# A change to a kernel

A Trainium2 kernel in Tile. Each change is traced through the code before it is run; then its result is given, and at the end why.

## The inputs

From the reference program:

~~~python
D_MODEL = 1024
BATCH = 1
SEQ = 256
DEPTH = 2
MEM_LEN = 256
HEAD_DIM = D_MODEL // 16
H_NA = 6
H_DIL = 6
H_MEM = 4
W_NA = H_NA * HEAD_DIM
W_DIL = H_DIL * HEAD_DIM
W_MEM = H_MEM * HEAD_DIM
MIX_WIDTH = W_NA + W_DIL + W_MEM
IN_WIDTH = 3 * W_NA + 3 * W_DIL + W_MEM
GRID_W = 64
NA_KH = 8
NA_KW = 16
NA_QROWS = 2
RPB_H = 2 * NA_KH - 1
RPB_W = 2 * NA_KW - 1
DIL_CFG = ((128, 1), (512, 4), (2048, 16))
DIL_QBLOCK = 128
ROPE_THETA = 10000.0
D_FF = 2816
N_EXPERTS = 8
TOP_K = 2
D_FF_EXPERT = 3584
MOE_BLOCK = 256
N_DENSE = (DEPTH + 1) // 2
N_MOE = DEPTH // 2
RMS_EPS = 1e-6
NEG_INF = -1e30
kernel_name = "hybrid_na_dilated_mem_moe_encoder"
_drawn_inputs = setup_inputs
def setup_inputs(seed: int = 0) -> dict:
    key = jax.random.key(seed)
    ks = jax.random.split(key, 24)
    f32 = jnp.float32
    def nrm(k, shape, scale):
        return jax.random.normal(k, shape, f32) * scale
    def gain(k, shape):
        return 1.0 + 0.05 * jax.random.normal(k, shape, f32)
    return {
        "x": nrm(ks[0], (BATCH, SEQ, D_MODEL), 1.0),
        "mem": nrm(ks[1], (BATCH, MEM_LEN, D_MODEL), 1.0),
        "g_attn": gain(ks[2], (DEPTH, D_MODEL)),
        "w_in": nrm(ks[3], (DEPTH, D_MODEL, IN_WIDTH), D_MODEL ** -0.5),
        "g_qk_na": gain(ks[4], (DEPTH, 2, HEAD_DIM)),
        "rpb_na": nrm(ks[5], (DEPTH, H_NA, RPB_H, RPB_W), 0.1),
        "g_qk_dil": gain(ks[6], (DEPTH, 2, HEAD_DIM)),
        "g_mem": gain(ks[7], (DEPTH, D_MODEL)),
        "w_mem_kv": nrm(ks[8], (DEPTH, D_MODEL, 2 * W_MEM), D_MODEL ** -0.5),
        "g_qk_mem": gain(ks[9], (DEPTH, 2, HEAD_DIM)),
        "g_out": gain(ks[10], (DEPTH, MIX_WIDTH)),
        "w_out": nrm(ks[11], (DEPTH, MIX_WIDTH, D_MODEL), MIX_WIDTH ** -0.5),
        "g_ffn": gain(ks[12], (DEPTH, D_MODEL)),
        "w_gate_dense": nrm(ks[13], (N_DENSE, D_MODEL, D_FF), D_MODEL ** -0.5),
        "w_up_dense": nrm(ks[14], (N_DENSE, D_MODEL, D_FF), D_MODEL ** -0.5),
        "w_down_dense": nrm(ks[15], (N_DENSE, D_FF, D_MODEL), D_FF ** -0.5),
        "w_router": nrm(ks[16], (N_MOE, D_MODEL, N_EXPERTS), D_MODEL ** -0.5),
        "w_gate_moe": nrm(ks[17], (N_MOE, N_EXPERTS, D_MODEL, D_FF_EXPERT), D_MODEL ** -0.5),
        "w_up_moe": nrm(ks[18], (N_MOE, N_EXPERTS, D_MODEL, D_FF_EXPERT), D_MODEL ** -0.5),
        "w_down_moe": nrm(ks[19], (N_MOE, N_EXPERTS, D_FF_EXPERT, D_MODEL), D_FF_EXPERT ** -0.5),
    }
def setup_inputs(seed=0):
    import zlib
    import numpy as np
    out = dict(_drawn_inputs(seed))
    spreads = {}
    factors = {}
    for name, (base, spread) in spreads.items():
        noise = np.random.default_rng([zlib.crc32(name.encode()), seed]).standard_normal(out[name].shape)
        drawn = base * np.exp(spread * noise) if base else spread * noise
        out[name] = __import__('jax').numpy.asarray(drawn.astype(out[name].dtype))
    for name, factor in factors.items():
        out[name] = (out[name] * factor).astype(out[name].dtype)
    return out
~~~

## The kernel

This version passes the check below. Parts that the changes do not touch are left out, as marked.

~~~python
import math
from contextlib import ExitStack
import concourse.bass as bass
import concourse.tile as tile
from concourse import mybir
from concourse._compat import with_exitstack
F32 = mybir.dt.float32
F32R = mybir.dt.float32r
BF16 = mybir.dt.bfloat16
I32 = mybir.dt.int32
AF = mybir.ActivationFunctionType
ALU = mybir.AluOpType
AX = mybir.AxisListType
D = 1024
T = 256
KT = D // 128
NT = T // 128
HD = 64
H_NA, H_DIL, H_MEM = 6, 6, 4
W_NA, W_DIL, W_MEM = H_NA * HD, H_DIL * HD, H_MEM * HD
GRID_W = 64
ROWS = T // GRID_W
NA_KH, NA_KW = 8, 16
RPB_H, RPB_W = 2 * NA_KH - 1, 2 * NA_KW - 1
DFF = 2816
NE = 8
DFE = 3584
EPS = 1e-6
CAP = 128
NEG = -1e30
C_ID, C_MADD, C_ROPE, C_LNC = 0, 128, 192, 448
C_IOTA = C_LNC + 2 * T
C_LT, C_NUM, C_ROWS, C_TRI, C_END = C_IOTA + 128, C_IOTA + 192, C_IOTA + 200, C_IOTA + 206, C_IOTA + 334
@with_exitstack
def encoder_kernel(ctx: ExitStack, tc: tile.TileContext, a: dict, consts: bass.AP, out: bass.AP):
    nc = tc.nc
    PSUM = bass.MemoryType.PSUM
    SPL, AHEAD = 3, 2
    const = ctx.enter_context(tc.tile_pool(name="const", bufs=1, reuse_waits="tile"))
    h = const.tile([128, NT, D], F32, name="h")
    cs = const.tile([128, 128], F32, name="cs")
    ones = const.tile([128, 1], F32, name="ones")
    gt = const.tile([128, 72], F32, name="gt")
    gq8 = const.tile([128, 8], F32, name="gq8")
# ... lines 45 to 47 left out
    G_ATTN, G_MEM, G_OUT, G_FFN, G_NA, G_QM = 0, 16, 32, 48, 64, 68
    groups = []
    raws = [const.tile([128, 2048], F32, name=f"raw{i}") for i in range(3)]
    his = [const.tile([128, 2048], F32R, name=f"whi{i}", tag=f"whi{i}") for i in range(SPL)]
    los = [const.tile([128, 2048], F32R, name=f"wlo{i}", tag=f"wlo{i}") for i in range(SPL)]
    slots, sent = [], [None]
    raw, spl, whole, free, once = {}, {}, list(raws), [], []
    pos_ = {"dma": 0, "split": 0, "use": 0, "end": 1 << 30, "most": 1 << 30}
    def wmat(ap, c0, n, kk=4):
        v = ap.rearrange("(k p) n -> p k n", p=128)
        return [v[:, i:i + kk, c0:c0 + n] for i in range(0, KT, kk)]
    def wrows(ap, k0, k1):
        v = ap.rearrange("(k p) n -> p k n", p=128)
        return [v[:, i:min(i + 2, k1), :] for i in range(k0, k1, 2)]
    def shaped(t, g):
        return t[:, :g.shape[1] * g.shape[2]].rearrange("p (a b) -> p a b", a=g.shape[1])
    def load(dst, src):
        with tc.issue_after(sent[0]) if sent and sent[0] else ExitStack():
            dma = nc.sync.dma_start(dst, src)
        if sent:
            sent[0] = dma.ins
    def halves(t):
        return [t[:, :1024], t[:, 1024:]]
# ... lines 71 to 84 left out
    def issue_split(engine=None):
# ... lines 86 to 88 left out
        slot = (his[i % SPL], los[i % SPL]) if i < n_dense else slots[(i - n_dense) % len(slots)]
        hi, lo = (shaped(x, g) for x in slot)
# ... lines 91 to 98 left out
        if any(t is x for x in once):
# ... lines 100 to 103 left out
        else:
            raw[i] = t
    def next_group(ahead=None):
        i = pos_["use"]
        if ahead is None:
            ahead = AHEAD if i < n_dense else len(slots) - 1
        while pos_["split"] < min(len(groups), i + 1 + ahead, pos_["most"]):
            issue_split()
        pos_["use"] += 1
        return spl.pop(i)
    def more_raw(tag):
        for i in range(2):
            whole.append(const.tile([128, 2048], F32, name=f"raw{tag}{i}", tag=f"{tag}{i}"))
        fill()
    def released(i):
        free.append(raw.pop(i))
        fill()
    O_DIL, O_MEM = 3 * W_NA, 3 * W_NA + 3 * W_DIL
# ... lines 122 to 124 left out
    for l in range(2):
# ... lines 126 to 129 left out
        for c0, n in proj_cols:
# ... lines 131 to 134 left out
        if l == 0:
            groups += wmat(a["w_mem_kv"][1], 0, W_MEM, 8)
            for c0, n in ffn_chunks:
                kk = 8 if n <= 256 else 4
                groups += wmat(a["w_gate_dense"][0], c0, n, kk) + wmat(a["w_up_dense"][0], c0, n, kk)
            groups += wrows(a["w_down_dense"][0], 0, DFF // 128)
    n_dense = len(groups)
    def expert_groups(e, chunks, pairs=False):
        wg, wu = ([v.rearrange("e (k p) n -> p (e k) n", p=128) for v in (a[nm][0, bass.ds(e, 1)],)][0]
                  for nm in ("w_gate_moe", "w_up_moe"))
        wd = a["w_down_moe"][0, bass.ds(e, 1)].rearrange("e (k p) n -> p (e k) n", p=128)
        res = []
        for i, c in enumerate(chunks):
            c0 = c * 512
            ks = range(0, KT, 2)
            order = [(w, k) for k in ks for w in (wg, wu)] if pairs else [(w, k) for w in (wg, wu) for k in ks]
            res += [w[:, k:k + 2, c0:c0 + 512] for w, k in order]
            for b in chunks[max(i - 1, 0):i] + (chunks[-1:] if c == chunks[-1] else []):
                res += [wd[:, k:k + 1, :] for k in range(4 * b, 4 * b + 4)]
        return res
    NCH = DFE // 512
    groups += expert_groups(0, list(range(NCH)))
    def mm3(ps, xs, ws, start, stop):
        (xh, xl), (wh, wl) = xs, ws
        nc.tensor.matmul(ps, xh, wh, start=start, stop=False)
        nc.tensor.matmul(ps, xh, wl, start=False, stop=False)
        return nc.tensor.matmul(ps, xl, wh, start=False, stop=stop).ins
    def rsqrt(pool, dst, src, scale, n):
        shape = [128] + (n if isinstance(n, list) else [n])
        xv, y, t = (pool.tile(shape, F32, name=f"rs_{v}{math.prod(shape)}", tag=f"rs_{v}", bufs=2) for v in "xyt")
        E = nc.vector
        E.tensor_scalar(xv, src, scale, EPS, op0=ALU.mult, op1=ALU.add)
        E.tensor_scalar(y.bitcast(I32), xv.bitcast(I32), -0.5, float(0x5F3759DF), op0=ALU.mult, op1=ALU.add)
        for i in range(3):
            E.tensor_tensor(t, y, y, op=ALU.mult)
            E.scalar_tensor_tensor(t, t, -0.5, xv, op0=ALU.mult, op1=ALU.mult)
            E.scalar_tensor_tensor(dst if i == 2 else y, t, 1.5, y, op0=ALU.add, op1=ALU.mult)
    def row_rstd(pool, dst, src):
        ss = pool.tile([128, NT, 2], F32, name="ss", bufs=2)
        for part in range(4):
            last = square(pool.tile([128, D // 2], F32, name="junk"), ss, src, part)
        rstd_of(pool, dst, ss)
        return last
    def square(junk, ss, src, part):
        q, t = divmod(part, NT)
        return nc.scalar.activation(junk, src[:, t, q * 512:q * 512 + 512], AF.Square, accum_out=ss[:, t, q:q + 1]).ins
    def rstd_of(pool, dst, ss):
        nc.vector.tensor_tensor(ss[:, :, 0], ss[:, :, 0], ss[:, :, 1], op=ALU.add)
        rsqrt(pool, dst, ss[:, :, 0], 1.0 / D, NT)
    def gcol(base, l, k):
        return gt[:, base + 8 * l + k:base + 8 * l + k + 1]
    def dense():
        st = ExitStack()
        with st:
            dp = st.enter_context(tc.tile_pool(name="dense", bufs=1))
            psum = st.enter_context(tc.tile_pool(name="densep", bufs=1, space=PSUM))
            cd = dp.tile([128, C_IOTA - C_MADD], F32, name="cd")
            mh1 = const.tile([128, KT, T], F32R, name="mh1", tag="m0")
            ml1 = const.tile([128, KT, T], F32R, name="ml1", tag="m1")
            vm = [dp.tile([128, NT, W_MEM], F32, name=f"vm{l}") for l in range(2)]
            kmT = [dp.tile([128, 2, T], F32, name=f"kmT{l}") for l in range(2)]
            rs_m = dp.tile([128, NT], F32, name="rs_m")
# ... lines 197 to 201 left out
            warm = dp.tile([128, 1], F32, name="warm")
            nc.scalar.activation(warm, ones, AF.Exp)
            def bank(tag, bufs):
                return psum.tile([128, 512], F32, name=tag, tag=tag, bufs=bufs)
            def acc():
                return bank("acc", 3)
            def sbank():
                return bank("s", 2)
            def tr():
                return bank("tr", 2)
            def transposed(src, dst_h, dst_l, gbase, l):
                for k in range(KT):
                    pt = (sbank if k % 2 else tr)()
                    for t in range(NT):
                        nc.tensor.transpose(pt[:, t * 128:(t + 1) * 128], src[:, t, k * 128:(k + 1) * 128], ident)
                    g = gcol(gbase, l, k)
                    last = nc.scalar.activation(dst_h[:, k, :], pt[:, :T], AF.Copy, scale=g)
                    nc.vector.scalar_tensor_tensor(dst_l[:, k, :], pt[:, :T], g, dst_h[:, k, :].bitcast(F32),
                                                   op0=ALU.mult, op1=ALU.subtract)
                return tc.issue_after(last.ins)
# ... lines 222 to 235 left out
            def head_norm(pool, src, n, between=None):
                v = src.rearrange("p t (h d) -> p t h d", d=HD)
                sq = pool.tile([128, NT, 6, HD], F32, name="hn_sq", tag="hn", bufs=2)[:, :, :n]
                ss = pool.tile([128, NT, 6], F32, name="hn_ss", bufs=2)[:, :, :n]
                rs = pool.tile([128, NT, 6], F32, name="hn_rs", bufs=2)[:, :, :n]
                nc.scalar.activation(sq, v, AF.Square)
                nc.vector.reduce_sum(ss, sq, axis=AX.X)
                rsqrt(pool, rs, ss, 1.0 / HD, [NT, n])
                if between:
                    between()
                nc.vector.tensor_tensor(v, v, rs[:, :, :, None].to_broadcast([128, NT, n, HD]), op=ALU.mult)
            def to_heads(dst, src, c0, scale):
                pt = tr()
                for t in range(NT):
                    nc.tensor.transpose(pt[:, t * 128:(t + 1) * 128], src[:, t, c0:c0 + 128], ident)
                if scale is None:
                    nc.scalar.activation(dst, pt[:, :T], AF.Copy)
                else:
                    nc.scalar.activation(dst, pt[:, :T], AF.Copy, scale=scale)
            def mem_keys(pool, l, xh, xl):
                km = pool.tile([128, NT, W_MEM], F32, name="km", tag="q_mem")
                def done(t, ps):
                    nc.scalar.activation(km[:, t, :], ps[:, :W_MEM], AF.Copy, scale=rs_m[:, t:t + 1])
                project(xh, xl, W_MEM, done)
                head_norm(pool, km, H_MEM)
                return km
            def mem_turn(l, km):
                for j in range(2):
                    to_heads(kmT[l][:, j, :], km, j * 128, gt[:, G_QM + 2 * l + 1:G_QM + 2 * l + 2])
            def mem_values(l, xh, xl):
                def done(t, ps):
                    nc.scalar.activation(vm[l][:, t, :], ps[:, :W_MEM], AF.Copy, scale=rs_m[:, t:t + 1])
                return project(xh, xl, W_MEM, done)
            def attention_layer(l):
                with ExitStack() as sa:
                    ap = sa.enter_context(tc.tile_pool(name=f"attn{l}", bufs=1, reuse_waits="tile"))
                    wk = ap
                    uh = const.tile([128, KT, T], F32R, name="uh", tag="u0")
                    ul = const.tile([128, KT, T], F32R, name="ul", tag="u1")
                    qk_dil = ap.tile([128, NT, 2 * W_DIL], F32, name="qk_dil")
                    qk_na = ap.tile([128, NT, 2 * W_NA], F32, name="qk_na")
                    v_dil = ap.tile([128, NT, W_DIL], F32, name="v_dil")
                    v_na = ap.tile([128, NT, W_NA], F32, name="v_na")
                    qTd = ap.tile([128, 3, T], F32, name="qTd")
                    kTd = ap.tile([128, 3, T], F32, name="kTd")
                    qmT = ap.tile([128, 2, T], F32, name="qmT")
                    rope = ap.tile([128, 2, NT, 2, HD], F32, name="rope")
                    gdil = ap.tile([128, 2, HD], F32, name="gdil")
                    rs_u = ap.tile([128, NT], F32, name="rs_u")
                    rs_o = ap.tile([128, 3, NT], F32, name="rs_o")
                    if l == 0:
                        mt = ap.tile([128, NT, D], F32, name="mt", tag="bias")
                        mh = ap.tile([128, KT, T], F32R, name="mh", tag="oh")
                        ml = ap.tile([128, KT, T], F32R, name="ml", tag="ol")
                        grow = ap.tile([72, 128], F32, name="grow", tag="sq", bufs=3)
# ... lines 291 to 312 left out
                    win = [ap.tile([128, H_NA // 2, span], F32, name=f"win{i}", tag=f"win{i}") for i in range(2)]
# ... lines 314 to 330 left out
                    bias = ap.tile([128, H_NA, 2 + ROWS, GRID_W], F32, name="bias", tag="bias")
# ... lines 332 to 341 left out
                    qT = ap.tile([128, 3, T], F32, name="qT", tag="win0")
                    kT = ap.tile([128, 3, T], F32, name="kT", tag="win1")
                    oh = ap.tile([128, KT, T], F32R, name="oh", tag="oh")
                    ol = ap.tile([128, KT, T], F32R, name="ol", tag="ol")
                    sqs = {}
                    def attend(grp, pr, qT, kT, v, biases):
                        po, pTs = bank("o", 1), []
                        for j in range(2):
# ... lines 350 to 354 left out
                            mn = wk.tile([128, NT], F32, name="mn", bufs=4)
                            ls = wk.tile([128, NT], F32, name="ls", bufs=4)
                            p = wk.tile([128, NT, T], F32, name="p", bufs=3)
# ... lines 358 to 380 left out
                            pT = wk.tile([128, NT, T], F32, name="pT", bufs=2)
# ... lines 382 to 389 left out
                        sq = wk.tile([128, T], F32, name="sq", tag="sq", bufs=3)
# ... lines 391 to 398 left out
                    def group_rstd(grp, width):
                        pss = bank("o", 1)
                        for t in range(NT):
                            nc.tensor.matmul(pss[:, t:t + 1], sqs[grp][:, t * 128:(t + 1) * 128], ones,
                                             start=True, stop=True)
                        rsqrt(wk, rs_o[:, grp, :], pss[:, :NT], 1.0 / width, NT)
                    def out_proj(grp, b0, banks):
                        banks, c0 = list(banks), 0
                        while c0 < D:
# ... lines 408 to 419 left out
                            c0 += n
                    def cols(dst, c0, n):
                        def done(t, ps):
                            nc.scalar.activation(dst[:, t, c0:c0 + n], ps[:, :n], AF.Copy, scale=rs_u[:, t:t + 1])
                        project(uh, ul, n, done)
                    def na_bias(hd):
                        return [bias[:, hd, 2 - 2 * t:2 - 2 * t + ROWS].rearrange("p a b -> p (a b)")
                                for t in range(NT)]
                    def dil_bias(hd):
                        return [lnc[:, t, :] for t in range(NT)]
                    for s in range(2):
                        cols(qk_dil, s * W_DIL, W_DIL)
                        x = qk_dil.rearrange("p t (s h d) -> p t s h d", s=2, d=HD)[:, :, s]
                        def turned():
                            t1 = wk.tile([128, NT, H_DIL, HD], F32, name="rp1", tag="hn", bufs=2)
                            rb = [rope[:, s, :, i, None, :].to_broadcast([128, NT, H_DIL, HD]) for i in range(2)]
                            nc.gpsimd.tensor_tensor(t1, x, rb[1], op=ALU.mult)
                            nc.vector.tensor_tensor(x, x, rb[0], op=ALU.mult)
                            hf = HD // 2
                            nc.vector.tensor_tensor(x[..., :hf], x[..., :hf], t1[..., hf:], op=ALU.add)
                            nc.vector.tensor_tensor(x[..., hf:], x[..., hf:], t1[..., :hf], op=ALU.add)
# ... lines 441 to 453 left out
                    q_mem = ap.tile([128, NT, W_MEM], F32, name="q_mem", tag="q_mem")
# ... lines 455 to 476 left out
            def dense_ffn():
                with ExitStack() as sf:
                    fp = sf.enter_context(tc.tile_pool(name="ffn", bufs=1, reuse_waits="tile"))
                    NF = DFF // 128
                    uh = const.tile([128, KT, T], F32R, name="uh", tag="u0")
                    ul = const.tile([128, KT, T], F32R, name="ul", tag="u1")
                    rs = fp.tile([128, NT], F32, name="rs")
# ... lines 484 to 486 left out
                    hTh = fp.tile([128, NF, T], F32R, name="hTh", tag="hTh")
                    hTl = fp.tile([128, NF, T], F32R, name="hTl", tag="hTl")
                    for c0, n in ffn_chunks:
# ... lines 490 to 492 left out
                        def keep(t, ps):
                            gu.append(ps)
                        project(uh, ul, n, keep)
                        sg = [fp.tile([128, 512], F32, name="sg", bufs=2)[:, :n] for _ in range(NT)]
# ... lines 497 to 500 left out
                        for t in range(NT):
                            hc = fp.tile([128, 512], F32, name="hc", bufs=2)[:, :n]
# ... lines 503 to 529 left out
    def moe():
        with ExitStack() as st:
            mp = st.enter_context(tc.tile_pool(name="moe", bufs=1, reuse_waits="tile"))
            psum = st.enter_context(tc.tile_pool(name="moep", bufs=1, space=PSUM, reuse_waits="tile"))
            for i in range(RAW_MOE):
                whole.append(mp.tile([128, 2048], F32, name=f"rawm{i}"))
# ... lines 536 to 540 left out
            slots.append(halves(const.tile([128, 2048], F32R, name="wlast", tag=f"whi{b}")))
            def tr():
                return psum.tile([128, 512], F32, name="tr", bufs=2)
            def cb():
                return psum.tile([128, 512], F32, name="cb", bufs=2)
            ss = mp.tile([128, NT, 2], F32, name="ss")
            rs = mp.tile([128, NT], F32, name="rs")
            cm = mp.tile([128, C_TRI - C_IOTA], F32, name="cm")
            load(cm, consts[:, C_IOTA:C_TRI])
            tri = mp.tile([128, 128], F32, name="tri", tag="th", bufs=2)
            load(tri, consts[:, C_TRI:])
            hg = mp.tile([128, NT, D], F32, name="hg")
            gf = a["g_ffn"][1]
            load(hg[:, 1, :], bass.AP(tensor=gf.tensor, offset=gf.offset, ap=[[0, 128], [1, D]]))
            wr = mp.tile([128, KT, 32], F32, name="wr", tag="sg", bufs=2)
            padded = nc.gpsimd.memset(wr, 0.0)
            load(wr[:, :, :NE], a["w_router"][0].rearrange("(k p) e -> p k e", p=128))
            acc = mp.tile([128, 2048], F32, name="once")
            free.append(mp.tile([128, 1024], F32, name="rawh"))
# ... lines 560 to 562 left out
            phTs = [mp.tile([128, T], F32R, name=f"phT{i}") for i in range(3)]
            yh = mp.tile([128, 2, 512], F32R, name="yh", tag="yh")
            yl = mp.tile([128, 2, 512], F32R, name="yl", tag="yl")
# ... lines 566 to 568 left out
            whole.append(const.tile([128, 2048], F32, name="rawlast", tag=f"wlo{b}"))
            fill()
            junk = mp.tile([128, 512], F32, name="junk", tag="th", bufs=2)
# ... lines 572 to 578 left out
            hTs = [mp.tile([128, 4, T], F32, name=f"hT{i}", tag=f"x2{i}") for i in range(2)]
            more = psum.tile([128, 2, 512], F32, name="y", bufs=1)
# ... lines 581 to 592 left out
            pl = psum.tile([128, 512], F32, name="gu", bufs=2)
# ... lines 594 to 596 left out
            lgT = mp.tile([128, T], F32, name="lgT", tag="ph")
            def busy(ins, n):
                idle = psum.tile([128, 2, 512], F32, name="y", bufs=1)
                with tc.issue_after(ins):
                    for _ in range(n):
                        nc.tensor.matmul(idle[:, 0, :T], hTs[0][:, 0, :128], hTs[0][:, 0, :], start=True, stop=True)
# ... lines 603 to 606 left out
            lg = mp.tile([128, NT, NE], F32, name="lg")
# ... lines 608 to 612 left out
            first = mp.tile([128, NT, NE], F32, name="first")
            rank0 = mp.tile([128, NT], F32, name="rank0")
            selb0 = mp.tile([128, NT], BF16, name="selb0")
# ... lines 616 to 619 left out
            trib = mp.tile([128, 128], BF16, name="trib", tag="sg", bufs=2)
            oneb = mp.tile([128, 128], BF16, name="oneb", tag="tl", bufs=2)
            nc.vector.tensor_copy(trib, tri)
            nc.vector.memset(oneb, 1.0)
            def places(sel, n):
                pp = tr()
                nc.tensor.matmul(pp[:, 0:n], trib, sel[0], start=True, stop=True)
                nc.tensor.matmul(pp[:, n:2 * n], trib, sel[1], start=True, stop=False)
                nc.tensor.matmul(pp[:, n:2 * n], oneb, sel[0], start=False, stop=True)
                nc.tensor.matmul(pp[:, 2 * n:3 * n], oneb, sel[0], start=True, stop=False)
                return pp, nc.tensor.matmul(pp[:, 2 * n:3 * n], oneb, sel[1], start=False, stop=True)
            pp, placed = places([selb0[:, t:t + 1] for t in range(NT)], 1)
            busy(placed.ins, 1)
            pos0 = mp.tile([128, NT], F32, name="pos0")
            nc.vector.tensor_tensor(pos0, rank0, pp[:, :NT], op=ALU.add)
            regs = mp.tile([128, 2 * NE], I32, name="regs")
            nc.vector.tensor_copy(regs[:, 0:1], pp[:, NT:NT + 1])
            xs = [[mp.tile([128, KT, CAP], F32R, name=f"x{i}{j}", tag=f"x{i}{j}") for j in range(2)] for i in range(3)]
            posS = mp.tile([128, NT, NE], F32, name="posS")
            gateS = mp.tile([128, NT, NE], F32, name="gateS")
            def one_hot(col, io, w=CAP):
                ph = mp.tile([128, NT, CAP], F32, name="ph", tag="ph")
                shape = [128, NT, CAP // w, w]
                nc.vector.tensor_tensor(ph.rearrange("p t (a b) -> p t a b", b=w),
                                        io[:, None, None, :w].to_broadcast(shape),
                                        (pos if col == 0 else posS)[:, :, col:col + 1, None].to_broadcast(shape),
                                        op=ALU.is_equal)
                return ph
            def turn_hot(ph, dst):
                pt = tr()
                for t in range(NT):
                    nc.tensor.transpose(pt[:, t * 128:(t + 1) * 128], ph[:, t, :], ident)
                nc.scalar.activation(dst, pt[:, :T], AF.Copy)
            def gather(col, first, slot, bank, between=None):
                io = cm[:, :128]
                if first:
                    io = mp.tile([128, 128], F32, name="io2", tag="eqm")
                    nc.vector.tensor_scalar(io, cm[:, :128], float(first), None, op0=ALU.add)
                at = pos0[:, :, None] if col == 0 else posS[:, :, col:col + 1]
                ph = mp.tile([128, NT, CAP], F32, name="ph", tag="ph")
                for t in range(NT):
                    last = nc.vector.tensor_scalar(ph[:, t, :], io, at[:, t], rs[:, t:t + 1], op0=ALU.is_equal,
                                                   op1=ALU.mult)
                xh, xl = xs[slot]
                for q in range(2):
                    px = bank().rearrange("p (k c) -> p k c", k=4)
                    for k in range(4):
                        kk = q * 4 + k
                        for t in range(NT):
                            nc.tensor.matmul(px[:, k, :], hg[:, t, kk * 128:(kk + 1) * 128], ph[:, t, :],
                                             start=t == 0, stop=t == NT - 1)
                    if between and q == 0:
                        got = between(last.ins)
                    d = xh[:, q * 4:q * 4 + 4, :]
                    nc.scalar.activation(d, px, AF.Copy)
                    nc.vector.tensor_tensor(xl[:, q * 4:q * 4 + 4, :], px, d.bitcast(F32), op=ALU.subtract)
                if slot == 2 or col == 1:
                    turn_hot(one_hot(col, io), phTs[slot])
                return got if between else None
            m1 = mp.tile([128, NT], F32, name="m1")
            gtm = mp.tile([128, NT, NE, NE], F32, name="gtm")
            eqm = mp.tile([128, NT, NE, NE], F32, name="eqm")
            rank = mp.tile([128, NT, NE], F32, name="rank")
            sel = mp.tile([128, NT, NE], F32, name="sel")
            selb = mp.tile([128, NT, NE], BF16, name="selb")
# ... lines 685 to 687 left out
            def choices(ins):
                with tc.issue_after(ins):
                    nc.vector.tensor_tensor(gtm, lj, li, op=ALU.is_gt)
                    nc.vector.tensor_tensor(eqm, lj, li, op=ALU.is_equal)
                    nc.vector.tensor_tensor(eqm, eqm, lt[:, None].to_broadcast([128, NT, NE, NE]), op=ALU.mult)
                    nc.vector.tensor_tensor(gtm, gtm, eqm, op=ALU.add)
                    nc.vector.reduce_sum(rank, gtm, axis=AX.X)
                    nc.vector.tensor_scalar(selb, rank, 1.5, None, op0=ALU.is_lt)
                    nc.vector.tensor_scalar(sel, rank, 1.5, None, op0=ALU.is_lt)
                    nc.vector.reduce_max(m1, lg, axis=AX.X)
                return places([selb[:, t, :] for t in range(NT)], NE)[0]
            pp = gather(0, 0, 0, cb, choices)
            pos = mp.tile([128, NT, NE], F32, name="pos")
            nc.vector.scalar_tensor_tensor(pos.rearrange("p t e -> p (t e)"), sel.rearrange("p t e -> p (t e)"),
                                           -1024.0, pp[:, :2 * NE], op0=ALU.mult, op1=ALU.add)
            cnt = mp.tile([128, NE], F32, name="cnt")
            nc.vector.tensor_copy(cnt, pp[:, 2 * NE:3 * NE])
            gate = mp.tile([128, NT, NE], F32, name="gate")
            gs = mp.tile([128, NT], F32, name="gs")
# ... lines 707 to 714 left out
            nc.vector.tensor_tensor(gate, gate, gs[:, :, None].to_broadcast([128, NT, NE]), op=ALU.mult)
            def take(y):
                for q in range(2):
                    nc.scalar.activation(yh[:, q, :], y[q], AF.Copy)
                for q in range(2):
                    nc.vector.tensor_tensor(yl[:, q, :], y[q], yh[:, q, :].bitcast(F32), op=ALU.subtract)
            def combine(col, slot, bank):
                for q in range(2):
                    for t in range(NT):
                        pc = bank()
                        ts = slice(t * 128, t * 128 + 128)
                        pq = phTs[slot][:, ts]
                        nc.tensor.matmul(pc, pq, yh[:, q, :], start=True, stop=False)
                        nc.tensor.matmul(pc, pq, yl[:, q, :], start=False, stop=True)
                        hv = h[:, t, q * 512:q * 512 + 512]
                        nc.vector.scalar_tensor_tensor(hv, pc, gateS[:, t, col:col + 1], hv, op0=ALU.mult, op1=ALU.add)
            yacc = [once[i].rearrange("p (q n) -> p q n", q=2) for i in range(2)]
            def segment(seg, mode, before, after):
                pos_["end"] = pos_["use"] + 12 * len(seg[2])
                if isinstance(mode, int):
                    small_segment(seg, mode, before, after)
                else:
                    for i in range(pos_["use"], pos_["split"]):
                        if i in raw:
                            released(i)
                    split_segment(seg, mode, before, after)
                while pos_["split"] < min(len(groups), pos_["end"] + len(slots) - 1):
                    issue_split()
                assert pos_["use"] == pos_["end"]
            def small_segment(seg, w, before, after):
# ... lines 745 to 747 left out
                xr = mp.tile([128, KT, 64], F32, name="xr", tag="tl", bufs=2)[:, :, :w]
                for q in range(2):
                    ks = slice(q * 4, q * 4 + 4)
                    nc.gpsimd.tensor_tensor(xr[:, ks, :], xs[slot][0][:, ks, :w].bitcast(F32),
                                            xs[slot][1][:, ks, :w].bitcast(F32), op=ALU.add)
                y = psum.tile([128, 2, 512], F32, name="y", bufs=1)[:, 0, :n]
                for i in range(pos_["use"], pos_["split"]):
                    spl.pop(i)
                def take_raw(many):
                    i = pos_["use"]
                    pos_["use"] += many
                    return list(range(i, i + many)), [shaped(raw[j], groups[j]) for j in range(i, i + many)]
                def gate_up():
                    ps = psum.tile([128, 512], F32, name="gu", bufs=2)[:, :n]
                    for ks in ([0, 1], [2, 3], [4, 5], [6, 7]) if paired[col] else ([0, 1, 2, 3, 4, 5, 6, 7],):
                        taken, v = take_raw(len(ks))
                        half = len(ks) // 2
                        for k in ks:
                            for j in range(ng):
                                m, c0 = j * n // 512, j * n % 512
                                nc.tensor.matmul(ps[j * w:j * w + w, :], xr[:, k, :],
                                                 v[m * half + (k - ks[0]) // 2][:, k % 2, c0:c0 + n],
                                                 start=k == 0, stop=k == KT - 1)
                            if k % 2 and len(ks) == KT:
                                released(taken.pop(0))
                        for i in taken:
                            released(i)
                    t = mp.tile([128, 512], F32, name="sg", bufs=2)[:, :n]
                    nc.scalar.copy(t, ps)
                    return t
                def turn(t):
                    nf = n // 128
                    pt = tr().rearrange("p (f c) -> p f c", f=4)[:, :nf, :]
                    for f in range(nf):
                        nc.tensor.transpose(pt[:, f, :], t[:, f * 128:(f + 1) * 128], ident)
                    s = mp.tile([128, 4, 64], F32, name="hs", tag="th", bufs=2)[:, :nf, :]
                    nc.scalar.activation(s, pt[:, :, :64], AF.Silu)
                    nc.vector.tensor_tensor(s, pt[:, :, 64:], s, op=ALU.mult)
                    return [s[:, f % nf, f // nf * w:f // nf * w + w] for f in range(4)]
                def down(s, first, last):
                    for f in range(4):
                        taken, v = take_raw(1)
                        for j in range(ng):
                            nc.tensor.matmul(y[j * w:j * w + w, :], s[f], v[0][:, 0, j * n:j * n + n],
                                             start=first and f == 0, stop=last and f == 3)
                        released(taken[0])
                s = None
                for c in chunks:
                    t = gate_up()
                    for col_, slot_, v in before[chunks.index(c):][:1]:
                        if v:
                            take(v)
                        combine(col_, slot_, cb)
                    if c == 0:
                        turn_hot(one_hot(col, cm[:, :128], w), phTs[slot])
                    if s is not None:
                        down(s, c == chunks[1], False)
                    s = turn(t)
                    if c == chunks[-1]:
                        for g in after:
                            gather(*g, cb)
                        pos_["split"] = pos_["end"]
                down(s, len(chunks) == 1, True)
                rows = [cm[:, 198 + ng + j:199 + ng + j] for j in range(ng)]
                hi, lo = ([v.rearrange("p q c -> p (q c)")[:, j * n:j * n + n] for j in range(ng)] for v in (yh, yl))
                for j in range(ng):
                    nc.scalar.activation(hi[j], y, AF.Copy, scale=rows[j])
                for j in range(ng):
                    nc.vector.scalar_tensor_tensor(lo[j], y, rows[j], hi[j].bitcast(F32), op0=ALU.mult,
                                                   op1=ALU.subtract)
            def split_segment(seg, mode, before, after):
                col, slot, chunks, final = seg
                tiles = [slot, 2] if mode == "two" else [slot]
                bank = tr if mode == "two" else cb
                if mode == "two" and col != 1:
                    gather(col, CAP, 2, bank)
                y0 = psum.tile([128, 2, 512], F32, name="y", bufs=1)
                y = [[y0[:, q, :] for q in range(2)]]
                if mode == "two":
                    y.append([cb() for _ in range(2)])
                def turn(hc):
                    pt = tr().rearrange("p (f c) -> p f c", f=4)
                    for f in range(4):
                        nc.tensor.transpose(pt[:, f, :], hc[:, f * 128:(f + 1) * 128], ident)
                    th = mp.tile([128, 4, 128], F32R, name="th", bufs=2)
                    tl = mp.tile([128, 4, 128], F32R, name="tl", bufs=2)
                    nc.scalar.activation(th, pt, AF.Copy)
                    nc.vector.tensor_tensor(tl, pt, th.bitcast(F32), op=ALU.subtract)
                    return th, tl
                def gate_up():
                    hcs = [mp.tile([128, 512], F32, name="sg", bufs=2) for _ in tiles]
                    ps = {}
                    def part(m, kg, i, w):
                        if i == 0 and kg == 0:
                            ps[m] = [psum.tile([128, 512], F32, name="gu", bufs=2) for _ in tiles]
                        x = xs[tiles[i]]
                        for k in range(2):
                            kk = kg * 2 + k
                            mm3(ps[m][i], (x[0][:, kk, :], x[1][:, kk, :]), (w[0][:, k, :], w[1][:, k, :]),
                                kk == 0, kk == KT - 1)
                        if kg == 3 and m == 0:
                            nc.scalar.activation(hcs[i], ps[m][i], AF.Silu)
                        elif kg == 3:
                            nc.vector.tensor_tensor(hcs[i], ps[m][i], hcs[i], op=ALU.mult)
                    if mode == "two":
                        for kg in range(4):
                            w = next_group()
                            for i in range(2):
                                part(0, kg, i, w)
                        ws = [next_group(len(slots) - 1 - kg) for kg in range(4)]
                        for i in range(2):
                            for kg in range(4):
                                part(1, kg, i, ws[kg])
                            if len(chunks) == 1:
                                hcs[i] = turn(hcs[i])
                    else:
                        for gi in range(8):
                            m, kg = (gi % 2, gi // 2) if paired[col] else (gi // 4, gi % 4)
                            part(m, kg, 0, next_group())
                    return hcs
                def down(ths, first, last):
                    for f in range(4):
                        wh, wl = next_group()
                        for i, (th, tl) in enumerate(ths):
                            for q in range(2):
                                sl = slice(q * 512, q * 512 + 512)
                                mm3(y[i][q], (th[:, f, :], tl[:, f, :]), (wh[:, 0, sl], wl[:, 0, sl]),
                                    first and f == 0, last and f == 3)
                ths = None
                for c in chunks:
                    hcs = gate_up()
                    for col_, slot_, v in before[chunks.index(c):][:1]:
                        if v:
                            take(v)
                        combine(col_, slot_, bank)
                    if c == 0 and col != 1:
                        turn_hot(one_hot(col, cm[:, :128]), phTs[slot])
                    if ths is not None:
                        down(ths, c == chunks[1], False)
                    ths = hcs if mode == "two" and len(chunks) == 1 else [turn(hc) for hc in hcs]
                    if c == chunks[-1]:
                        for g in after:
                            gather(*g, bank)
                down(ths, len(chunks) == 1, True)
                for i in reversed(range(len(tiles))):
                    v = y[i]
                    if col == 1:
                        for q in range(2):
                            if chunks[0] == 0:
# ... lines 897 to 913 left out
            rk = mp.tile([128, NE], F32, name="rk")
            perm = mp.tile([128, NE, NE], F32, name="perm", tag="sg", bufs=2)
            srt = mp.tile([128, NT, NE, NE], F32, name="srt", tag="gtm")
            tie = mp.tile([128, NE, NE], F32, name="tie", tag="eqm")
# ... lines 918 to 939 left out
            plan = [((0, 0, every, True), [(2, 0, 1)]),
# ... lines 941 to 953 left out
                    ((3, 1, every, True), [(4, 0, 1)]),
                    ((1, 0, [6], True), []),
                    ((4, 1, every, True), [])]
            for seg, _ in plan[1:]:
                groups.extend(expert_groups(ids[seg[0] - 1], seg[2], paired[seg[0]]))
            before = []
            def states():
                return [dict(raw), dict(spl), list(free), dict(pos_)]
            sent.clear()
            for seg, after in plan:
                saved, left = states(), []
                def arm(mode):
                    for d, v in zip((raw, spl, free, pos_), saved):
                        d.clear()
                        d.extend(v) if isinstance(d, list) else d.update(v)
                    segment(seg, mode, before if seg[3] else [], after)
                    left.append([[(k, id(v)) for k, v in sorted(raw.items())], sorted(spl), [id(v) for v in free],
                                 dict(pos_)])
# ... lines 972 to 974 left out
                def choose(modes):
                    if len(modes) == 1:
                        return arm(modes[0][0])
                    with tc.If(n > modes[0][1]) as br:
                        arm(modes[0][0])
                    with br.Else():
                        choose(modes[1:])
                choose(modes)
                assert all(x == left[0] for x in left), left
                if seg[3]:
                    before = [(*seg[:2], None)] + ([(1, 2, [yacc[1][:, q, :] for q in range(2)])] if col == 1 else [])
            combine(*before[0][:2], cb)
            ov = out.rearrange("b (t p) d -> p (b t) d", p=128)
            for q in range(2):
                for t in range(NT):
                    sl = slice(q * 512, q * 512 + 512)
                    nc.sync.dma_start(ov[:, t, sl], h[:, t, sl])
    RAW_MOE = 3
# ... lines 993 to 995 left out
_INS = ["x", "mem", "g_attn", "w_in", "g_qk_na", "rpb_na", "g_qk_dil", "g_mem", "w_mem_kv", "g_qk_mem",
# ... lines 997 to 1007 left out
    col = p % GRID_W
# ... lines 1009 to 1028 left out
def kernel(**inputs):
# ... lines 1030 to 1036 left out
    for name in _INS:
# ... lines 1038 to 1040 left out
        args[name] = nc.dram_tensor(f"in_{name}_dram", x.shape, _mybir.dt.from_np(x.dtype), kind="ExternalInput").ap()
    cat = [_np.asarray(inputs[nm]).reshape(16, 128) for nm in ("g_attn", "g_mem", "g_out", "g_ffn")]
    for nm in ("g_qk_na", "g_qk_mem"):
        cat.append(_np.tile(_np.asarray(inputs[nm]).reshape(4, HD), (1, 2)))
    arrays["gains_dram"] = _np.ascontiguousarray(_np.concatenate(cat))
    args["gains"] = nc.dram_tensor("gains_dram", (72, 128), F32, kind="ExternalInput").ap()
    arrays["consts_dram"] = _constants()
    consts = nc.dram_tensor("consts_dram", (128, C_END), F32, kind="ExternalInput").ap()
    out = nc.dram_tensor("out_dram", (1, T, D), F32, kind="ExternalOutput").ap()
# ... lines 1050 to 1054 left out
~~~

## The check

Each version is built for the chip and then run in the instruction-level simulator with its race detector on. The run must end, and the outputs must be finite and agree with the reference within bounds. A version can fail by a data race, a semaphore race, a deadlock, NaN or inf, wrong values, a read of memory that it has not written, or a refusal by the build. The simulator fills memory that was never written with NaN and refuses most reads of bytes that still belong to an earlier tile. Tile gives a tile its slot at its first write; tiles of one tag take their slots in the order in which the code first writes them, while other ready work may be reordered; a deadlock over slots is found when the kernel is built.

## Change 1, to the kernel above

~~~diff
--- before.py
+++ after.py
@@ -139,7 +139,7 @@
                 groups += wmat(a["w_gate_dense"][0], c0, n, kk) + wmat(a["w_up_dense"][0], c0, n, kk)
             groups += wrows(a["w_down_dense"][0], 0, DFF // 128)
     n_dense = len(groups)
-    def expert_groups(e, chunks, pairs=False):
+    def expert_groups(e, chunks, pairs=False, by_columns=False):
         wg, wu = ([v.rearrange("e (k p) n -> p (e k) n", p=128) for v in (a[nm][0, bass.ds(e, 1)],)][0]
                   for nm in ("w_gate_moe", "w_up_moe"))
         wd = a["w_down_moe"][0, bass.ds(e, 1)].rearrange("e (k p) n -> p (e k) n", p=128)
@@ -148,9 +148,13 @@
             c0 = c * 512
             ks = range(0, KT, 2)
             order = [(w, k) for k in ks for w in (wg, wu)] if pairs else [(w, k) for w in (wg, wu) for k in ks]
-            res += [w[:, k:k + 2, c0:c0 + 512] for w, k in order]
-            for b in chunks[max(i - 1, 0):i] + (chunks[-1:] if c == chunks[-1] else []):
-                res += [wd[:, k:k + 1, :] for k in range(4 * b, 4 * b + 4)]
+            both = [w[:, k:k + 2, c0:c0 + 512] for w, k in order]
+            before, this = ([wd[:, k:k + 1, :] for k in range(4 * b, 4 * b + 4)] for b in (c - 1, c))
+            last = c == chunks[-1]
+            if by_columns and last:
+                this = [wd[:, 4 * c:4 * c + 4, k:k + 256] for k in range(0, D, 256)]
+                both, before = before, both
+            res += both + (before if i else []) + (this if last else [])
         return res
     NCH = DFE // 512
     groups += expert_groups(0, list(range(NCH)))
@@ -728,6 +732,28 @@
                         nc.tensor.matmul(pc, pq, yl[:, q, :], start=False, stop=True)
                         hv = h[:, t, q * 512:q * 512 + 512]
                         nc.vector.scalar_tensor_tensor(hv, pc, gateS[:, t, col:col + 1], hv, op0=ALU.mult, op1=ALU.add)
+            ov = out.rearrange("b (t p) d -> p (b t) d", p=128)
+            ends = []
+            def finish(c, y):
+                x = xs[c // 2 * 2][c % 2].rearrange("p k c -> p (k c)")
+                hi, lo = x[:, :256], x[:, 256:512]
+                nc.scalar.activation(hi, y, AF.Copy)
+                nc.vector.tensor_tensor(lo, y, hi.bitcast(F32), op=ALU.subtract)
+                ends.append((c, hi, lo))
+                if c:
+                    store(*ends.pop(0))
+                if c == 3:
+                    store(*ends.pop(0))
+            def store(c, hi, lo):
+                col, slot = plan[-1][0][:2]
+                pc = cb()
+                for t in range(NT):
+                    pq, pv = phTs[slot][:, t * 128:t * 128 + 128], pc[:, t * 256:t * 256 + 256]
+                    nc.tensor.matmul(pv, pq, hi, start=True, stop=False)
+                    nc.tensor.matmul(pv, pq, lo, start=False, stop=True)
+                    hv = h[:, t, c * 256:c * 256 + 256]
+                    nc.vector.scalar_tensor_tensor(hv, pv, gateS[:, t, col:col + 1], hv, op0=ALU.mult, op1=ALU.add)
+                    nc.sync.dma_start(ov[:, t, c * 256:c * 256 + 256], hv)
             yacc = [once[i].rearrange("p (q n) -> p q n", q=2) for i in range(2)]
             def segment(seg, mode, before, after):
                 pos_["end"] = pos_["use"] + 12 * len(seg[2])
@@ -750,6 +776,8 @@
                     ks = slice(q * 4, q * 4 + 4)
                     nc.gpsimd.tensor_tensor(xr[:, ks, :], xs[slot][0][:, ks, :w].bitcast(F32),
                                             xs[slot][1][:, ks, :w].bitcast(F32), op=ALU.add)
+                last_of_all = seg is plan[-1][0]
+                rows = [cm[:, 198 + ng + j:199 + ng + j] for j in range(ng)]
                 y = psum.tile([128, 2, 512], F32, name="y", bufs=1)[:, 0, :n]
                 for i in range(pos_["use"], pos_["split"]):
                     spl.pop(i)
@@ -784,6 +812,22 @@
                     nc.scalar.activation(s, pt[:, :, :64], AF.Silu)
                     nc.vector.tensor_tensor(s, pt[:, :, 64:], s, op=ALU.mult)
                     return [s[:, f % nf, f // nf * w:f // nf * w + w] for f in range(4)]
+                def down_columns(s):
+                    for c in range(4):
+                        taken, v = take_raw(1)
+                        z = psum.tile([128, 512], F32, name="gu", bufs=2)[:, :256]
+                        for f in range(4):
+                            j = f % ng * w
+                            nc.tensor.matmul(z[j:j + w, :], s[f], v[0][:, f, :], start=f < ng, stop=f >= 4 - ng)
+                        released(taken[0])
+                        finish(c, z)
+                def take_parts():
+                    hi, lo = ([v.rearrange("p q c -> p (q c)")[:, j * n:j * n + n] for j in range(ng)] for v in (yh, yl))
+                    for j in range(ng):
+                        nc.scalar.activation(hi[j], y, AF.Copy, scale=rows[j])
+                    for j in range(ng):
+                        nc.vector.scalar_tensor_tensor(lo[j], y, rows[j], hi[j].bitcast(F32), op0=ALU.mult,
+                                                       op1=ALU.subtract)
                 def down(s, first, last):
                     for f in range(4):
                         taken, v = take_raw(1)
@@ -793,6 +837,9 @@
                         released(taken[0])
                 s = None
                 for c in chunks:
+                    if last_of_all and c == chunks[-1]:
+                        down(s, c == chunks[1], True)
+                        take_parts()
                     t = gate_up()
                     for col_, slot_, v in before[chunks.index(c):][:1]:
                         if v:
@@ -800,23 +847,22 @@
                         combine(col_, slot_, cb)
                     if c == 0:
                         turn_hot(one_hot(col, cm[:, :128], w), phTs[slot])
-                    if s is not None:
+                    if last_of_all and c == chunks[-1]:
+                        combine(col, slot, cb)
+                    elif s is not None:
                         down(s, c == chunks[1], False)
                     s = turn(t)
                     if c == chunks[-1]:
                         for g in after:
                             gather(*g, cb)
                         pos_["split"] = pos_["end"]
+                if last_of_all:
+                    return down_columns(s)
                 down(s, len(chunks) == 1, True)
-                rows = [cm[:, 198 + ng + j:199 + ng + j] for j in range(ng)]
-                hi, lo = ([v.rearrange("p q c -> p (q c)")[:, j * n:j * n + n] for j in range(ng)] for v in (yh, yl))
-                for j in range(ng):
-                    nc.scalar.activation(hi[j], y, AF.Copy, scale=rows[j])
-                for j in range(ng):
-                    nc.vector.scalar_tensor_tensor(lo[j], y, rows[j], hi[j].bitcast(F32), op0=ALU.mult,
-                                                   op1=ALU.subtract)
+                take_parts()
             def split_segment(seg, mode, before, after):
                 col, slot, chunks, final = seg
+                last_of_all = seg is plan[-1][0]
                 tiles = [slot, 2] if mode == "two" else [slot]
                 bank = tr if mode == "two" else cb
                 if mode == "two" and col != 1:
@@ -875,6 +921,9 @@
                                     first and f == 0, last and f == 3)
                 ths = None
                 for c in chunks:
+                    if last_of_all and c == chunks[-1]:
+                        down(ths, c == chunks[1], True)
+                        take(y[0])
                     hcs = gate_up()
                     for col_, slot_, v in before[chunks.index(c):][:1]:
                         if v:
@@ -882,12 +931,23 @@
                         combine(col_, slot_, bank)
                     if c == 0 and col != 1:
                         turn_hot(one_hot(col, cm[:, :128]), phTs[slot])
-                    if ths is not None:
+                    if last_of_all and c == chunks[-1]:
+                        combine(col, slot, bank)
+                    elif ths is not None:
                         down(ths, c == chunks[1], False)
                     ths = hcs if mode == "two" and len(chunks) == 1 else [turn(hc) for hc in hcs]
                     if c == chunks[-1]:
                         for g in after:
                             gather(*g, bank)
+                if last_of_all:
+                    for c in range(4):
+                        wh, wl = next_group()
+                        zc = psum.tile([128, 512], F32, name="gu", bufs=2)[:, :256]
+                        (th, tl), = ths
+                        for f in range(4):
+                            mm3(zc, (th[:, f, :], tl[:, f, :]), (wh[:, f, :], wl[:, f, :]), f == 0, f == 3)
+                        finish(c, zc)
+                    return
                 down(ths, len(chunks) == 1, True)
                 for i in reversed(range(len(tiles))):
                     v = y[i]
@@ -955,7 +1015,7 @@
                     ((1, 0, [6], True), []),
                     ((4, 1, every, True), [])]
             for seg, _ in plan[1:]:
-                groups.extend(expert_groups(ids[seg[0] - 1], seg[2], paired[seg[0]]))
+                groups.extend(expert_groups(ids[seg[0] - 1], seg[2], paired[seg[0]], seg is plan[-1][0]))
             before = []
             def states():
                 return [dict(raw), dict(spl), list(free), dict(pos_)]
@@ -983,12 +1043,6 @@
                 assert all(x == left[0] for x in left), left
                 if seg[3]:
                     before = [(*seg[:2], None)] + ([(1, 2, [yacc[1][:, q, :] for q in range(2)])] if col == 1 else [])
-            combine(*before[0][:2], cb)
-            ov = out.rearrange("b (t p) d -> p (b t) d", p=128)
-            for q in range(2):
-                for t in range(NT):
-                    sl = slice(q * 512, q * 512 + 512)
-                    nc.sync.dma_start(ov[:, t, sl], h[:, t, sl])
     RAW_MOE = 3
     pos_["most"] = n_dense
     dense()
~~~

### Trace

1. Hunks in order.
- `expert_groups`: new flag `by_columns`; for the last chunk the down weights become four `[128,4,256]` column groups, and the previous chunk's down rows move ahead of gate/up.
- New `ov`, `ends`, `finish`, `store`: write `xs[0][0]`, `xs[0][1]`, `xs[2][0]`, `xs[2][1]` (F32R), take a PSUM tile of tag `cb`, update `h`, DMA to `out`.
- `small_segment`: `last_of_all`; `rows` moved up.
- New `down_columns` (PSUM tag `gu`, tile `z`) and `take_parts` (old tail, writes `yh`, `yl`).
- Small loop: early `down` and `take_parts` before the last `gate_up`; `combine(col, slot, cb)` after it; ends in `down_columns`.
- `split_segment`: same reordering; four `zc` tiles of tag `gu`, `mm3`, `finish`.
- Plan: `by_columns` set for `plan[-1][0]`, which is `(4, 1, every, True)`.
- Final `combine` and the four output DMAs removed.

2. Do the group lists still match their consumers? Without `by_columns`: `both + before + this`, where `before` now uses `c - 1` instead of `chunks[i-1]`. Equal for contiguous chunks; for `[6]`, i = 0 drops `before`. With `by_columns`, c = 6, i = 6: after the swap the sum is 4 down rows of chunk 5, 8 gate/up groups, 4 column groups. The consumers take `down` (4), `gate_up` (8), four column groups (4). Total 8 + 5×12 + 16 = 84 = `12 * len(seg[2])` for seven chunks, so `pos_["use"] == pos_["end"]` holds. Each column group holds 4×256 = 1024 fp32 per partition, the same as `wd[:, k:k + 1, :]` and as `halves`. `every` is defined in left-out lines; seven chunks is taken from `NCH`.

3. Split arm, accumulation in `y`. `down(ths, c == chunks[1], False)` at c = 1 starts with chunk 0; c = 2..5 add chunks 1..4; at c = 6 `down(ths, False, True)` adds chunk 5 and stops. `take(y[0])` reads the finished sum into `yh`, `yl`, and `combine(col, slot, bank)` adds it to `h` through `phTs[1]`, written at c == 0 by `turn_hot`. The `before` combine uses `before[chunks.index(c):][:1]`, at most entries 0 and 1, so its `yh` reads are long done at c = 6. Chunk 6 goes through `zc`: `mm3` over f = 0..3 with start at f == 0 writes all 128 partitions × 256 columns. The contribution splits linearly: chunks 0..5 plus chunk 6. `(th, tl), = ths` needs one tile, so mode "two" would raise at trace time; the modes list is left out and is not guessed at.

4. `finish` and `store` by hand. c = 0: `xs[0][0]`, ends = [0]. c = 1: `xs[0][1]`, store(0). c = 2: `xs[2][0]`, store(1). c = 3: `xs[2][1]`, store(2), store(3); `ends` is empty for the next arm. The segment's own operand is `xs[1]`, untouched, and `after` is `[]`. ScalarE and VectorE write F32R from PSUM as `gather` does into these tiles; `hi` is written before `lo` reads it. In `store`, t = 0 uses columns 0..255 of `pc`, t = 1 columns 256..511. The second `start=True` clears bits of the bank but the first group is already closed, and the Trainium skill, PSUM — Partial Sum Buffer, states that only bits are cleared, not data. VectorE has one PSUM input, `pv`. The matmul for t = 1 and the read for t = 0 share a bank inside one tile, which Tile orders. The DMAs cover t ∈ {0,1} × four column blocks of 256: all of `out`, once per arm, each after its `hv` update. The removed block held no explicit waits; `before` after the last segment is no longer consumed.

5. Slots. `z`/`zc` share name `gu` with `bufs=2`: trip c = 2 needs the slot of c = 0, released after the two reads in `finish(0)`, which depend on c = 0's matmuls and on nothing of a later trip. `pc` rotates over two `cb` slots, each released after two VectorE updates. In the small arm, c = 5's `s` (tag `th`) is consumed by the early `down` before `turn` allocates the next. No cycle appears.

6. Small arm: what are `ng`, `n`, `w`? Their definition is left out. The printed lines bound them: `turn` transposes full 128-partition blocks of `t`, copied from all of `ps`, so ng·w = 128; gate plus up is 1024 columns, so ng·n = 1024. `xr` limits w to 64: (w, ng, n) is (64, 2, 512) or (32, 4, 256). The constants agree: `rows` columns 200, 201 for ng = 2 and 202..205 for ng = 4 fill `C_ROWS` to `C_TRI`.

7. Is all of `z` written before `finish` reads it? w = 64: f = 0, 2 go to partitions 0..63, f = 1, 3 to 64..127, `start=f < 2`, `stop=f >= 2`. w = 32: f = 0..3 go to partitions 0, 32, 64, 96, each with start and stop. All 128 partitions × 256 columns are written. The same page states that groups in different quadrants of one bank are independent and that column tiles may share a bank, so f = 1's start leaves f = 0's bits alone. The stationary `s[f]` is `[128, w]` from partition 0, as in `down`.

8. Are the partial sums added? Partition p = j·w + r of `z` holds the partial of slot r over the f with f % ng = j. `one_hot(col, cm[:, :128], w)` broadcasts `io[:w]` over `CAP // w` blocks, so `phTs[slot]` has a one at every p with p % w equal to the token's place. The matmul in `store` contracts over p and sums the ng partials. In `take_parts` the `rows[j]` mask picks one block because there blocks hold different columns; in `z` they hold the same columns, so no mask is wanted. `v[0][:, f, :]` is row block 4·6 + f, which pairs with `s[f]`.

9. Raw bookkeeping in the small arm. The early `down` takes four groups, each `released`; `down_columns` takes one per trip, four in all, and releases each after its matmuls. The count equals step 2's. `pos_["split"] = pos_["end"]` still runs at the last chunk. `fill` and `issue_split` are left out; group sizes and count are unchanged from the passing order, so the arm states compared by the `assert` follow the same sequence of pops.

10. Reuse of `xs[0]` and `xs[2]` inside the arms. These tiles hold tags `x00`, `x01`, `x20`, `x21`; `hTs` shared `x20`, `x21` earlier and is finished once `gather` into slot 2 for column 1 has written them. `finish` writes under the same tile names, so Tile orders the writes after the reads of the preceding segment `(1, 0, [6])`. No SBUF or PSUM allocation is added.

11. Weighing. No fault follows from the printed lines. The open points are the left-out modes of the last segment (a "two" arm would break the unpacking) and the output DMAs now issued within `tc.If` arms. The riskiest new access is `finish(c, z)` reading all 128 partitions of `z` and summing them unmasked; `j = f % ng * w` with `start=f < ng` covers the partitions, and the repeated one-hot of width `w` sums them. The forecast is a pass.

Verdict before the run: it passes the check (chance of passing: 76 in 100).

### Result

The version passed the check.

## Why change 1 passed

A near version read memory that it had not written, or went out of bounds:

~~~text
RuntimeError: Attempt to read data for psum tensor gu_23370 (id: 1058) accessed memory that's potentially conflicting with
  - gu_23227 (line 793, id: 1050)
~~~

From that version to this one (the hunks that bear on the fault; one other is left out):

~~~diff
--- before.py
+++ after.py
@@ -735,13 +735,9 @@
             ov = out.rearrange("b (t p) d -> p (b t) d", p=128)
             ends = []
-            def finish(c, y, row):
+            def finish(c, y):
                 x = xs[c // 2 * 2][c % 2].rearrange("p k c -> p (k c)")
                 hi, lo = x[:, :256], x[:, 256:512]
-                if row is None:
-                    nc.scalar.activation(hi, y, AF.Copy)
-                    nc.vector.tensor_tensor(lo, y, hi.bitcast(F32), op=ALU.subtract)
-                else:
-                    nc.scalar.activation(hi, y, AF.Copy, scale=row)
-                    nc.vector.scalar_tensor_tensor(lo, y, row, hi.bitcast(F32), op0=ALU.mult, op1=ALU.subtract)
+                nc.scalar.activation(hi, y, AF.Copy)
+                nc.vector.tensor_tensor(lo, y, hi.bitcast(F32), op=ALU.subtract)
                 ends.append((c, hi, lo))
                 if c:
@@ -818,13 +814,12 @@
                     return [s[:, f % nf, f // nf * w:f // nf * w + w] for f in range(4)]
                 def down_columns(s):
-                    z = psum.tile([128, 512], F32, name="gu", bufs=2)
                     for c in range(4):
                         taken, v = take_raw(1)
-                        j, c0 = c * 256 // n, c * 256 % n
+                        z = psum.tile([128, 512], F32, name="gu", bufs=2)[:, :256]
                         for f in range(4):
-                            nc.tensor.matmul(z[j * w:j * w + w, c0:c0 + 256], s[f], v[0][:, f, :],
-                                             start=f == 0, stop=f == 3)
+                            j = f % ng * w
+                            nc.tensor.matmul(z[j:j + w, :], s[f], v[0][:, f, :], start=f < ng, stop=f >= 4 - ng)
                         released(taken[0])
-                        finish(c, z[:, c0:c0 + 256], rows[j])
+                        finish(c, z)
                 def take_parts():
                     hi, lo = ([v.rearrange("p q c -> p (q c)")[:, j * n:j * n + n] for j in range(ng)] for v in (yh, yl))
~~~

The riskiest read is `finish(c, z)` in the small arm, which reads all 128 partitions × 256 columns of a PSUM tile of tag `gu`. `j = f % ng * w` with `start=f < ng` keeps it right. For w = 64 the four matmuls write partitions 0..63 and 64..127; for w = 32 they start at 0, 32, 64 and 96. The one-hot repeats every `w` partitions, so the matmul in `store` sums the partials.

The deciding rule is the check's: the simulator refuses most reads of bytes that still belong to an earlier tile, and this one among them. The near version wrote only `z[j * w:j * w + w, c0:c0 + 256]` and then read `z[:, c0:c0 + 256]`. At c = 0 that leaves 64 or 96 partitions unwritten. `scale=row` masks values after the read and does not avoid it. The message fits: reading `gu_23370` met `gu_23227`, likely an earlier `ps` of `gate_up` in that slot. The message does not name the reading instruction.

The masked read in `take_parts` is safe because `down` writes every block j of `y` first. Blocks sharing the bank rely on the Trainium skill, PSUM — Partial Sum Buffer: groups in different quadrants of one bank are independent. On the chip this is not run.

The trace in hindsight. Step 7 decided it by counting the partitions of `z` written before `finish` reads them; step 8 showed that no mask is wanted. The counts hold: 8 + 5×12 + 16 = 84, and `rows` columns 200..201 and 202..205. Step 6 inferred `w`, `ng` and `n` because their definition is left out. Steps 2 (`every`), 9 (`fill`, `issue_split`) and 10 (the gather into slot 2) also rested on left-out lines. The result settles step 11's doubts. The build traced every arm, so the last segment has no "two" mode. Output DMAs inside `tc.If` arms build, and they are issued in the arm taken. Arms that these inputs do not select are not run.

To carry over. When matmuls write partition slices of a fresh PSUM tile and a later instruction reads all 128 partitions, list the partitions written under that tile before each read, for every width. A zero mask applied by the reader does not excuse the unwritten ones.
